# A change to a kernel

A Trainium2 kernel in raw Bass. Each change is traced through the code before it is run; then its result is given, and at the end why.

## The inputs

From the reference program:

~~~python
D_MODEL = 1024
BATCH = 1
SEQ = 1024
DEPTH = 1
DEC_BATCH = 1
DEC_SEQ = 64
PAST_LEN = 512
CHUNK = 64
D_CONV = 1024
CONV_W = 3
N_HEADS = 16
N_KV_HEADS = 4
HEAD_DIM = 64
GQA_GROUP = N_HEADS // N_KV_HEADS
WINDOW = 128
WINDOW_CHUNKS = WINDOW // CHUNK
ROPE_THETA = 10000.0
ATTN_SCALE = HEAD_DIM ** -0.5
N_EXPERTS = 64
TOP_K = 8
N_EXPERT_GROUPS = 8
TOPK_GROUPS = 4
D_EXPERT = 256
D_SHARED = 256
ROUTED_SCALE = 2.5
DISPATCH_BLOCK = 128
EPS = 1e-6
Q_DIM = N_HEADS * HEAD_DIM
KV_DIM = N_KV_HEADS * HEAD_DIM
SPLITS = (D_CONV, D_CONV, D_CONV, Q_DIM, KV_DIM, KV_DIM, D_MODEL, D_MODEL)
D_IN = sum(SPLITS)
kernel_name = 'hybrid_stream_conv_swa_moe_step'
_drawn_inputs = setup_inputs
def setup_inputs(seed: int = 0) -> dict:
    key = jax.random.key(seed)
    ks = jax.random.split(key, 24)
    def nrm(k, shape, s):
        return jax.random.normal(k, shape, jnp.float32) * s
    L = DEPTH
    return {
        'x_prompt': nrm(ks[0], (BATCH, SEQ, D_MODEL), 1.0),
        'x_sample': nrm(ks[1], (DEC_BATCH, DEC_SEQ, D_MODEL), 1.0),
        'cache_k': nrm(ks[2], (L, DEC_BATCH, WINDOW, N_KV_HEADS, HEAD_DIM), 1.0),
        'cache_v': nrm(ks[3], (L, DEC_BATCH, WINDOW, N_KV_HEADS, HEAD_DIM), 1.0),
        'state_conv': nrm(ks[4], (L, DEC_BATCH, CONV_W - 1, D_CONV), 1.0),
        'c_prompt': nrm(ks[5], (BATCH, D_MODEL), 1.0),
        'c_sample': nrm(ks[6], (DEC_BATCH, D_MODEL), 1.0),
        'w_ada': nrm(ks[7], (L, D_MODEL, 6 * D_MODEL), 0.5 * D_MODEL ** -0.5),
        'b_ada': nrm(ks[8], (L, 6 * D_MODEL), 0.02),
        'w_in': nrm(ks[9], (L, D_MODEL, D_IN), D_MODEL ** -0.5),
        'w_conv': nrm(ks[10], (L, CONV_W, D_CONV), CONV_W ** -0.5),
        'w_conv_out': nrm(ks[11], (L, D_CONV, D_MODEL), D_CONV ** -0.5),
        'w_attn_o': nrm(ks[12], (L, Q_DIM, D_MODEL), Q_DIM ** -0.5),
        'attn_sinks': nrm(ks[13], (L, N_HEADS), 0.5),
        'w_mix_out': nrm(ks[14], (L, D_MODEL, D_MODEL), D_MODEL ** -0.5),
        'w_router': nrm(ks[15], (L, D_MODEL, N_EXPERTS), D_MODEL ** -0.5),
        'router_bias': nrm(ks[16], (L, N_EXPERTS), 0.01),
        'w_exp_gate': nrm(ks[17], (L, N_EXPERTS, D_MODEL, D_EXPERT), D_MODEL ** -0.5),
        'w_exp_up': nrm(ks[18], (L, N_EXPERTS, D_MODEL, D_EXPERT), D_MODEL ** -0.5),
        'w_exp_down': nrm(ks[19], (L, N_EXPERTS, D_EXPERT, D_MODEL), D_EXPERT ** -0.5),
        'w_sh_gate': nrm(ks[20], (L, D_MODEL, D_SHARED), D_MODEL ** -0.5),
        'w_sh_up': nrm(ks[21], (L, D_MODEL, D_SHARED), D_MODEL ** -0.5),
        'w_sh_down': nrm(ks[22], (L, D_SHARED, D_MODEL), D_SHARED ** -0.5),
        'final_gain': 1.0 + nrm(ks[23], (D_MODEL,), 0.02),
    }
def setup_inputs(seed=0):
    import zlib
    import numpy as np
    out = dict(_drawn_inputs(seed))
    spreads = {}
    factors = {'attn_sinks': 8.0, 'final_gain': 2.904}
    for name, (base, spread) in spreads.items():
        noise = np.random.default_rng([zlib.crc32(name.encode()), seed]).standard_normal(out[name].shape)
        drawn = base * np.exp(spread * noise) if base else spread * noise
        out[name] = __import__('jax').numpy.asarray(drawn.astype(out[name].dtype))
    for name, factor in factors.items():
        out[name] = (out[name] * factor).astype(out[name].dtype)
    return out
~~~

## The kernel

This version passes the check below. Parts that the changes do not touch are left out, as marked.

~~~python
import numpy as np
import concourse.bass as bass
from concourse import mybir
from contextlib import ExitStack
F32 = mybir.dt.float32
F32R = mybir.dt.float32r
BF16 = mybir.dt.bfloat16
I32 = mybir.dt.int32
ALU = mybir.AluOpType
ACT = mybir.ActivationFunctionType
AX = mybir.AxisListType
P = 128
D = 1024
KT = D // P
SEQ = 1024
DEC = 64
TOK = SEQ + DEC
NT = -(-TOK // P)
PAST = 512
CHUNK = 64
# ... lines 21 to 24 left out
NE, TOPK, NG, GS, TOPG = 64, 8, 8, 8, 4
# ... lines 26 to 32 left out
NCH, CH = 4, TOK // 4
WIDE = 352
THIRDS = ((0, WIDE), (WIDE, 2 * WIDE), (2 * WIDE, TOK))
BLK = P
MAX_BLOCKS = NE + (TOK * TOPK - NE) // BLK
NBP = MAX_BLOCKS + 5
NCOL = NBP
NTHR = -(-TOK // BLK)
# ... lines 41 to 46 stand in the diff
C_IC = C_IP + P
C_VAL = C_IC + NCOL
C_THR = C_VAL + NT * TOPK
C_IB = C_THR + NTHR
C_LOW = C_IB + NBP
C_ROW = C_LOW + NG * NG
# ... lines 53 to 85 left out
def rows_of(t):
    return P if t < NT - 1 else TOK - (NT - 1) * P
class Program:
    def __init__(self, nc, I, O):
        self.nc, self.I, self.O = nc, I, O
# ... lines 91 to 111 left out
    def sb(self, name, shape, dt=F32):
        cm = self.nc.sbuf_tensor(name, shape, dt)
        t = cm.__enter__()
        self.live[name] = cm
        return t
# ... lines 117 to 129 left out
    def build(self):
        nc = self.nc
        self.live = {}
        with self.top:
            self.con = self.sb("con", [P, C_END])
            self.ident = self.con[:, C_ID:C_ID + P]
            self.modcol = self.sb("modcol", [P, 2, 16])
# ... lines 137 to 143 stand in the diff
            self.place_w = self.sb("place_w", [P, NCOL])
            self.place_x = self.sb("place_x", [P, NCOL], I32)
            self.blk_ord = self.sb("blk_ord", [1, NBP], I32)
            self.blk_split = self.sb("blk_split", [1, NBP], I32)
            self.ord_e = self.sb("ord_e", [1, NE], I32)
            self.blk_e = self.sb("blk_e", [1, NBP], I32)
            self.n_pairs = self.sb("n_pairs", [1, 1], I32)
            self.sinks = self.sb("sinks", [P, 16 + NQ])
            SHARED = DSH // P * (TOK + D)
# ... lines 153 to 155 left out
            self.sh_a = shared[:, 0:DSH // P * TOK].rearrange("p (f n) -> p f n", n=TOK)
            self.sh_wd = shared[:, DSH // P * TOK:SHARED].rearrange("p (f n) -> p f n", n=D)
            self.oT_lo = self.cT_hi = self.alias("early_late_r", [P, KT, TOK], F32R)
# ... lines 159 to 165 left out
            self.oT = early_late[:, 0:KT * TOK].rearrange("p (k n) -> p k n", k=KT)
# ... lines 167 to 169 left out
            self.h_lo, self.hT = self.both("hT", [P, KT, TOK])
            self.oT_hi, self.cT = self.both("third", [P, KT, TOK])
# ... lines 172 to 176 left out
            self.h_hi, self.mix_w = self.both("fourth", [P, KT, TOK])
# ... lines 178 to 189 left out
            self.mT_r, self.mT = self.both("mT", [P, KT, TOK])
# ... lines 191 to 205 left out
    def front(self):
        nc, I = self.nc, self.I
        S = self.sem
# ... lines 209 to 224 left out
        with ExitStack() as st:
# ... lines 226 to 260 left out
            with nc.Block() as block:
                @block.sync
                def _(sp):
# ... lines 264 to 305 left out
                    rows = self.mod_rows.rearrange("(g r c j) p -> c g r (j p)", g=2, r=3, c=4)
                    for c in range(4):
                        sp.dma_start(rows[c], mrow[32 * c:32 * c + 2, :, :]).then_inc(mod_stored, 16)
# ... lines 309 to 319 left out
                def _(pool):
                    def rows(t):
                        R = rows_of(t)
# ... lines 323 to 327 left out
                    for t in range(5):
                        rows(t)
                    for t in range(NT):
                        v = slice(t * P, t * P + rows_of(t))
                        if 5 <= t + 3 < NT:
                            rows(t + 3)
# ... lines 334 to 415 left out
                def _(dve):
                    link = self.link_of(dve, "dve")
                    def norm(t):
                        R = rows_of(t)
                        dve.wait_ge(sq, t + 1)
                        dve.tensor_scalar(m[:R, t:t + 1], ss[:R, t:t + 1], 1.0 / D, EPS, ALU.mult, ALU.add).then_inc(ms, 1)
# ... lines 422 to 425 left out
                        dve.tensor_scalar(xn[:R, t % 2, :], x[:R, t % 3, :], ri[:R, t:t + 1], None,
                                          ALU.mult).then_inc(xn_ready, 1)
# ... lines 428 to 436 left out
                    def row(rnd):
                        dve.wait_ge(ada_step, (rnd + 1) * KT)
                        dve.scalar_tensor_tensor(mrow[:, rnd, :], pm[:, :], one[:, rnd:rnd + 1], mrow[:, rnd, :],
                                                 ALU.add, ALU.add).then_inc(row_done, 1)
                    def rope(u):
# ... lines 442 to 450 left out
                        s = sin[:R, t, :].unsqueeze(1).to_broadcast([R, nh, HALF])
                        for half in range(2):
                            dve.tensor_tensor(tc[:, :, half, :], src[:, :, half, :], c, ALU.mult)
                            last = dve.tensor_tensor(ts[:, :, half, :], src[:, :, 1 - half, :], s, ALU.mult)
                        link(last)
                        dve.sem_inc(rot_done, 1)
                        for half, sign in enumerate((ALU.subtract, ALU.add)):
# ... lines 458 to 460 left out
                            else:
                                dst = rot[:R, u % 2, :].rearrange("p (h w s d) -> p h w s d", w=2, s=2, d=HALF)[:, :, :, half, :]
                                a, b = (v[:, :, half, :].unsqueeze(2).to_broadcast([R, nh, 2, HALF]) for v in (tc, ts))
                            last = dve.tensor_tensor(dst, a, b, sign)
                        link(last)
                        dve.sem_inc(roped, 1)
# ... lines 467 to 469 left out
                    def split_h(t):
                        v = slice(t * P, t * P + rows_of(t))
# ... lines 472 to 484 left out
                    dve.tensor_tensor(cT[:, :, 0:2].rearrange("p k g -> p g k"), c_ld[:, :, :], c_sg[:, :, :],
                                      ALU.mult).then_inc(c_silu, 1)
# ... lines 487 to 495 left out
                    dve.sem_inc(mod_col, 1)
# ... lines 497 to 520 left out
                    dve.tensor_scalar(self.sinks[:, 8:16], self.sinks[:, 0:8], -1.0, None, ALU.mult)
                @block.scalar
                def _(act):
# ... lines 524 to 531 left out
                    def norm(t):
                        R = rows_of(t)
                        act.wait_ge(x_loaded[t % 3], 16 * (t // 3 + 1))
                        link(act.activation(junk[:R, :], x[:R, t % 3, :], ACT.Square, accum_out=ss[:R, t:t + 1]))
                        act.sem_inc(sq, 1)
                        act.wait_ge(ms, t + 1)
                        act.activation(r[:R, t:t + 1], m[:R, t:t + 1], ACT.Sqrt).then_inc(rt, 1)
                    def evac(t):
                        g = int(t == NT - 1)
                        R = rows_of(t)
# ... lines 542 to 547 left out
                    def values(u):
                        cb, t = units[u]
                        R = rows_of(t)
# ... lines 551 to 562 left out
                    def heads(u):
                        cb, t = units[u]
                        R = rows_of(t)
# ... lines 566 to 603 left out
    def attention(self):
        nc, I = self.nc, self.I
        S = self.sem
        zero_set, zeroed = S("zero_set"), S("sums_zeroed")
# ... lines 608 to 625 left out
        with ExitStack() as st:
# ... lines 627 to 629 left out
            zero = sb("zero", [P, 256])
# ... lines 631 to 639 left out
            sc = [ps(f"at_s{i}", [P, 2, 512]) for i in range(2)]
            pT = ps("at_pT", [P, 2, 512])
            po = [ps(f"at_po{i}", [P, 512]) for i in range(2)]
            with nc.Block() as block:
                @block.sync
                def _(sp):
# ... lines 646 to 656 stand in the diff
                @block.tensor
                def _(pe):
                    def scores(u):
                        n, hf = units[u]
                        ks, w = keys(n)
# ... lines 662 to 684 left out
                    def values(u):
# ... lines 686 to 690 left out
                        for step in range(len(of[0])):
                            for g in range(2):
                                rows, at, j = of[g][step]
                                kv = (hf * 2 + g) * HD
                                last = pe.matmul(po[u % 2][g * HD:g * HD + HD, 0:2 * P].rearrange("p (h q) -> p h q", h=2), V2[rows, at, kv:kv + HD],
                                                 pt[rows, u % 2, :, j * P:(j + 1) * P], start=(step == 0), stop=(step == len(of[0]) - 1))
# ... lines 697 to 707 left out
                def _(dve):
                    link = self.link_of(dve, "dve")
                    def head(u):
# ... lines 711 to 716 left out
                        link(dve.scalar_tensor_tensor(nm[:, b2, :], m[:, b2, :], -SCALE, nsink[:, hf * 4:hf * 4 + 4], ALU.mult, ALU.min))
                        dve.tensor_tensor(ds_[:, b2, :], sink[:, hf * 4:hf * 4 + 4], nm[:, b2, :], ALU.add).then_inc(mx, 1)
                    def tail(u):
# ... lines 720 to 723 left out
                        link(dve.tensor_tensor(z[:, b2, :], rs[:, b2, :], es[:, b2, :], ALU.add))
                        link(dve.reciprocal(rz[:, b2, :], z[:, b2, :]))
                        dve.tensor_tensor(pr[:, b2, :, 0:w], pr[:, b2, :, 0:w],
                                          rz[:, b2, :].unsqueeze(2).to_broadcast([P, 4, w]), ALU.mult).then_inc(pn, 1)
# ... lines 728 to 734 left out
                def _(act):
# ... lines 736 to 748 left out
                    def evac(u):
# ... lines 750 to 754 left out
                        rows, cols = slice(0, min(w, P)), slice(0, 384 if w == 3 * CHUNK else 2 * P)
                        act.copy(pt[rows, u % 2, :, cols], pT[rows, :, cols]).then_inc(ev, 1)
# ... lines 757 to 770 left out
    def conv_branch(self):
        nc, I, O = self.nc, self.I, self.O
        S = self.sem
# ... lines 774 to 784 left out
        with ExitStack() as st:
# ... lines 786 to 790 left out
            rows, trow = self.cv_small[0:40, 0, :], self.cv_small[0:32, 1, :]
            wst = sb("cv_wst", [P, 40])
            cb = [sb(f"cv_c{i}", [P, TOK]) for i in range(2)]
# ... lines 794 to 798 left out
            def pieces(half):
                p = ph[half]
                at = 2 * WIDE
                return ((0, p[:, 0:2, 0:WIDE], 0, at), (at, p[:, 2, 0:SEQ - at], at, SEQ),
                        (SEQ + 2, p[:, 2, SEQ - at:TOK - at], SEQ, TOK))
            def cut(ap, n):
                return ap.rearrange("p (c n) -> p c n", n=WIDE) if n == 2 * WIDE else ap
            with nc.Block() as block:
                @block.sync
                def _(sp):
                    self.clear_old(sp)
                    def load(i, jj):
                        at = COLS[jj % 3] + jj // 3 * P
                        cols = slice(at, at + P) if isinstance(i, int) and i == 0 else bass.ds(i * 256 + at, P)
# ... lines 813 to 829 left out
                def _(pe):
                    pe.wait_ge(small, 32)
                    pe.transpose(ph[0][:, 0, 0:40], rows[:, :], self.ident[0:40, 0:40]).then_inc(st_t, 1)
# ... lines 833 to 852 left out
                def _(act):
# ... lines 854 to 856 left out
                    def step(i, last):
                        for jj in range(6):
                            s = jj // 3
                            act.wait_ge(job, i * 6 + (jj + 1))
                            if jj % 3 == 0:
                                act.wait_ge(x_read, i * 2 + (s + 1))
                                act.copy(cb[s][:, 0:2 * WIDE].rearrange("p (c n) -> p c n", n=WIDE), ph[(3 * s) % 2][:, 0:2, 0:WIDE])
                                act.copy(cb[s][:, 2 * WIDE:TOK], ph[(3 * s) % 2][:, 2, 0:TOK - 2 * WIDE]).then_inc(c_read, 1)
# ... lines 865 to 875 left out
                def _(dve):
                    own = S("cv_dve_link")
                    dve.sem_inc(x_read, 2)
                    dve.sem_inc(b_read, 2)
# ... lines 880 to 895 left out
                        def link(ins):
                            count[0] += 1
                            ins.then_inc(own, 1)
                            dve.wait_ge(own, i * PER + count[0])
# ... lines 900 to 934 left out
                    dve.sem_inc(tail_ready, 1)
    def branch(self, name, gate_at, out_name, x32, x_hi, x_lo):
        nc, I = self.nc, self.I
        S = self.sem
# ... lines 939 to 954 left out
        with ExitStack() as st:
# ... lines 956 to 960 left out
            def parts(v, o):
                at = 2 * WIDE
                return ((v[:, 0:at].rearrange("p (c n) -> p c n", n=WIDE), ph[o][:, 0:2, 0:WIDE]),
                        (v[:, at:TOK], ph[o][:, 2, 0:TOK - at]))
            with nc.Block() as block:
                @block.sync
                def _(sp):
                    self.clear_old(sp)
                    def load(o, i):
                        src, at = ((I["w_in"][0], gate_at), (I[out_name][0], 0))[o]
                        cols = bass.ds(i * P + at, P) if not isinstance(i, int) else slice(i * P + at, i * P + at + P)
# ... lines 972 to 1017 left out
                def _(act):
# ... lines 1019 to 1031 left out
                    act.sem_inc(sig, 1)
# ... lines 1033 to 1040 left out
                def _(dve):
# ... lines 1042 to 1045 left out
                    def step(i, last):
# ... lines 1047 to 1050 left out
                        dst = mT[:, bass.ds(i, 1), :].rearrange("p k n -> p (k n)")
                        out = dst if first else t
                        for (to, _), (gate, of) in zip(parts(out, 1), parts(t, 1)):
                            last_part = dve.tensor_tensor(to, gate, of, ALU.mult)
                        if first:
                            last_part.then_inc(y, 1)
                        else:
                            last_part.then_inc(summed, 1)
                            dve.wait_ge(summed, i + 1)
                            dve.tensor_tensor(dst, dst, t[:, :], ALU.add).then_inc(y, 1)
                        if not last:
                            split(1, i + 1)
                    dve.sem_inc(y, 1)
# ... lines 1064 to 1071 left out
    def mix_and_route(self):
        nc, I = self.nc, self.I
        S = self.sem
# ... lines 1075 to 1095 left out
        LATER = TOK - CH
        x_split = (third[:, 0:KT * LATER].rearrange("p (k n) -> p k n", k=KT), self.mT_r[:, :, CH:TOK])
# ... lines 1098 to 1105 left out
        with ExitStack() as st:
# ... lines 1107 to 1127 left out
            wg_at = NF * (TOK + D) + used[0]
# ... lines 1129 to 1153 left out
            cnt = sb("cnt", [NE, 1])
            over = sb("over", [NE, NTHR])
            nblk = sb("nblk", [NE, 1])
            nblkh = sb("nblkh", [NE, P], BF16)
            eh = sb("eh", [NE, 1], BF16)
# ... lines 1159 to 1165 stand in the diff
            ohw = sb("ohw", [NE, NE], BF16)
            ordf, chg = after_mix(NBP)[0:1], after_mix(NBP)[0:1]
            startc = sb("startc", [NE, 1])
            endc = sb("endc", [NE, 1])
            startr = after_mix(NE)
# ... lines 1171 to 1173 left out
            sloti, lo, hi = (after_mix(NT * 8).bitcast(I32) for _ in range(3))
# ... lines 1175 to 1190 left out
            with nc.Block() as block:
                @block.sync
                def _(sp):
# ... lines 1194 to 1196 left out
                    def stores(t):
                        R = rows_of(t)
# ... lines 1199 to 1202 left out
                    def weights(t):
                        R = rows_of(t)
                        sp.wait_ge(chosen, t + 1)
                        sp.dma_start(self.h2_rows[t * P:t * P + R, D:D + NE], wd[:R, t % 2, :]).then_inc(wd_stored[t % 2], 16)
                    for t in range(NT):
                        R = rows_of(t)
# ... lines 1209 to 1232 left out
                    for w in range(2):
                        e = sp.value_load(self.ord_e[0:1, w:w + 1], min_val=0, max_val=NE - 1)
                        src = [I[n][0][bass.ds(e, 1)].rearrange("e (p k) n -> p (e k n)", p=P) for n in ("w_exp_gate", "w_exp_up", "w_exp_down")]
# ... lines 1236 to 1242 left out
                def _(pe):
                    def mix(t):
                        R = rows_of(t)
# ... lines 1246 to 1257 left out
                    def trans(t):
                        R = rows_of(t)
# ... lines 1260 to 1266 left out
                    def logits(t):
                        R = rows_of(t)
# ... lines 1269 to 1343 left out
                def _(act):
                    link = self.link_of(act, "act")
                    def evac(t):
                        R = rows_of(t)
# ... lines 1348 to 1352 left out
                    def sigmoid(t):
                        R = rows_of(t)
# ... lines 1355 to 1361 left out
                    def split_m(t):
                        R = rows_of(t)
# ... lines 1364 to 1371 left out
                    for t in range(NT):
                        R = rows_of(t)
# ... lines 1374 to 1378 left out
                        act.sem_inc(sq, 1)
# ... lines 1380 to 1414 left out
                def _(pool):
# ... lines 1416 to 1423 left out
                    pool.indirect_dma_start(first_rows, None, self.h2_rows, bass.IndirectOffsetOnAxis(ap=place_x[:, 0:1], axis=0),
                                            bounds_check=TOK - 1, oob_is_err=False).then_inc(self.rows_gathered[0], 16)
                @block.vector
                def _(dve):
                    link = self.link_of(dve, "dve")
                    def norm(t):
                        R = rows_of(t)
# ... lines 1431 to 1436 left out
                        link(dve.tensor_tensor(v.rearrange("p (a n) -> p a n", a=2), pm[t % 2][:R, :, :],
                                               bc[:R, g, 0, :].rearrange("p (a n) -> p a n", a=2), ALU.mult))
                        dve.tensor_tensor(v, v, x[:R, t % 2, :], ALU.add).then_inc(x2_done, 1)
                        dve.wait_ge(sq, t + 1)
                        dve.tensor_scalar(m[:R, t:t + 1], ss[:R, t:t + 1], 1.0 / D, EPS, ALU.mult, ALU.add).then_inc(ms, 1)
# ... lines 1442 to 1446 left out
                        link(dve.scalar_tensor_tensor(h2[:R, t % 2, :], v, ri[:R, t:t + 1], bc[:R, g, 2, :], ALU.mult, ALU.mult))
                        dve.tensor_tensor(h2[:R, t % 2, :], h2[:R, t % 2, :], bc[:R, g, 1, :], ALU.add).then_inc(h2_ready, 1)
                    def choose(t):
                        dve.wait_ge(sig, t + 1)
                        link(dve.tensor_tensor(biased[:, :], score[:, t, :], bias[:, :], ALU.add))
# ... lines 1452 to 1454 left out
                        link(dve.tensor_tensor(gsc[:, :], top[:, :, 0], top[:, :, 1], ALU.add))
# ... lines 1456 to 1458 left out
                        link(dve.tensor_scalar(gneg[:, :], grep[:, :], 3e38, -1e30, ALU.is_lt, ALU.mult))
                        link(dve.tensor_tensor(masked[:, :].rearrange("p (g e) -> p g e", e=GS), biased[:, :].rearrange("p (g e) -> p g e", e=GS),
                                               gneg[:, :].unsqueeze(2).to_broadcast([P, NG, GS]), ALU.add))
# ... lines 1462 to 1467 left out
                        link(dve.tensor_tensor(v, mask[:, t, :], score[:, t, :], ALU.mult))
                        link(dve.tensor_reduce(wsum[:, t:t + 1], v, AX.X, ALU.add))
                        link(dve.reciprocal(rsum[:, t:t + 1], wsum[:, t:t + 1]))
                        dve.tensor_scalar(v, v, rsum[:, t:t + 1], ROUTED_SCALE, ALU.mult, ALU.mult).then_inc(chosen, 1)
# ... lines 1472 to 1474 left out
                    def silu(q):
                        c, f = units[q]
                        dve.wait_ge(sh_sig, q + 1)
                        dve.tensor_tensor(s_[:, q % 2, :], s_[:, q % 2, :], ph(q)[:, 0, 0:CH], ALU.mult).then_inc(sh_gated, 1)
                        dve.wait_ge(sh_gated, q + 1)
                        dve.tensor_tensor(a_[:, f, c * CH:(c + 1) * CH], s_[:, q % 2, :], ph(q)[:, 1, 0:CH], ALU.mult).then_inc(sh_done, 1)
# ... lines 1481 to 1484 left out
                    def split_m(t):
                        R = rows_of(t)
# ... lines 1487 to 1520 left out
                    dve.sem_inc(mask_ready, 1)
# ... lines 1522 to 1524 left out
                    link(dve.tensor_reduce(nblk[:, :], over[:, :], AX.X, ALU.add))
                    link(dve.tensor_scalar(nblk[:, :], nblk[:, :], 1.0, None, ALU.max))
                    link(dve.tensor_scalar(size[:, :], nblk[:, :], float(NE), con[0:NE, C_ROW:C_ROW + 1], ALU.mult, ALU.subtract))
                    dve.tensor_copy(bcol[:, :], size[:, 0:1].to_broadcast([NE, NE])).then_inc(size_ready, 1)
                    dve.tensor_copy(nblkh[:, :], nblk[:, 0:1].to_broadcast([NE, P])).then_inc(nblk_ready, 1)
# ... lines 1530 to 1537 stand in the diff
                    dve.tensor_scalar(lessh[:, :], porow[:, :], ordc[:, 0:1], None, ALU.is_gt).then_inc(less_ready, 1)
                    dve.wait_ge(start_done, 1)
                    dve.wait_ge(ranked, 1)
                    link(dve.tensor_scalar(startr[:, :], psr[:, :], float(-BLK), KEY0, ALU.mult, ALU.add))
                    for t0, t1 in ((0, 8), (8, NT)):
                        last = dve.tensor_tensor(key[:, t0:t1, :], startr[:, :].unsqueeze(1).to_broadcast([P, t1 - t0, NE]),
                                                 pt[:, t0 // 8, 0:(t1 - t0) * NE].rearrange("p (t e) -> p t e", e=NE), ALU.subtract)
                    link(last)
                    link(dve.tensor_tensor(key[:, :, :], key[:, :, :], mask[:, :, :], ALU.mult))
# ... lines 1547 to 1549 left out
                    link(dve.tensor_scalar(sloti[:, :], key8[:, :, :].rearrange("p t j -> p (t j)"), -1.0, KEY0, ALU.mult, ALU.add))
                    dve.tensor_single_scalar(lo[:, :], sloti[:, :], P - 1, ALU.bitwise_and)
# ... lines 1552 to 1555 left out
                    link(dve.tensor_tensor(endc[:, :], startc[:, :], nblk[:, :], ALU.add))
                    link(dve.tensor_scalar(nbi[:, :], pst[0:1, 0:1], 1.0, None, ALU.add))
                    dve.tensor_copy(self.ord_e[:, :], small[0:1, exp_at:exp_at + NE]).then_inc(order_known, 1)
                    link(dve.tensor_scalar(cmpb[:, :], con[0:NE, C_IB:C_IB + NBP], startc[:, 0:1], None, ALU.is_ge))
                    dve.sem_inc(cmp_ready, 1)
# ... lines 1561 to 1567 left out
                    def one_hots(t):
# ... lines 1569 to 1572 left out
                        dve.tensor_tensor(hp[:, ring, :], con[:, C_IP:C_IP + P].unsqueeze(1).to_broadcast([P, TOPK, P]),
                                          lof[:, each].unsqueeze(2).to_broadcast([P, TOPK, P]), ALU.is_equal)
                        dve.tensor_tensor(hc[:, ring, :], con[:, C_IC:C_IC + NCOL].unsqueeze(1).to_broadcast([P, TOPK, NCOL]),
                                          hif[:, each].unsqueeze(2).to_broadcast([P, TOPK, NCOL]), ALU.is_equal).then_inc(equal, 1)
# ... lines 1577 to 1586 left out
                    link(dve.tensor_scalar(miss[:, :], tabf[:, :], 0.0, NOWHERE, ALU.is_equal, ALU.mult))
                    link(dve.scalar_tensor_tensor(tabf[:, :], tabf[:, :], -1.0, miss[:, :], ALU.add, ALU.add))
# ... lines 1589 to 1591 left out
                    link(dve.tensor_scalar(ordf[:, :], pblk[:, 0, :], -1.0, None, ALU.add))
# ... lines 1593 to 1596 left out
                    link(dve.tensor_scalar(ordf[:, :], ordf[:, :], 1.0, None, ALU.add))
                    link(dve.scalar_tensor_tensor(chg[:, :], ordf[:, :], float(NE), chg[:, :], ALU.is_lt, ALU.mult))
                    dve.tensor_tensor(self.blk_split[:, :], chg[:, :], ordf[:, :], ALU.mult)
                    for q in range(len(units) - 2, len(units)):
                        silu(q)
    def experts(self):
        nc, I, O = self.nc, self.I, self.O
# ... lines 1604 to 1610 stand in the diff
            S, ("cb_eps", "cb_scaled", "cb_tail_sum", "cb_gated", "cb_x3", "cb_root", "cb_out"))
        flat = self.mod_rows.rearrange("r p -> (r p)")
        rows_gathered, y_stored = self.rows_gathered, [self.kept_sem(f"ex_y_stored{i}") for i in range(2)]
        sp_turn = S("ex_sp_turn")
        idx, turn = S("ex_index"), S("ex_turn")
        transposed = S("ex_transposed")
        x_hi, x_lo = S("ex_x_hi"), S("ex_x_lo")
        gu_hi, gu_lo, dn_hi, dn_lo = S("ex_gu_hi"), S("ex_gu_lo"), S("ex_dn_hi"), S("ex_dn_lo")
# ... lines 1619 to 1627 left out
        with ExitStack() as st:
# ... lines 1629 to 1642 left out
            ixx = [sb(f"ex_index_gather{i}", [P, 1], I32) for i in range(2)]
            ixy = [sb(f"ex_index_scatter{i}", [P, 1], I32) for i in range(2)]
# ... lines 1645 to 1658 left out
            sums = [cb_room[:, t * D:(t + 1) * D] for t in range(NT)]
# ... lines 1660 to 1668 left out
            def table(eng, t, at, top):
                return eng.value_load(t[0:1, bass.ds(at, 1)], min_val=0, max_val=top)
            def gu_piece(part, slot, q):
                k = slice(2 * q, 2 * q + 2)
                return wgu[part][:, bass.ds(slot, 1), k, :].rearrange("p s k (a n) -> p (s a) k n", a=2)
            def gu_raw(slot, q):
                v = stage_gu[:, bass.ds(slot, 1), :].rearrange("p s (a k n) -> p (s a) k n", a=2, k=KT)
                return v[:, :, 2 * q:2 * q + 2, :]
            def dn_piece(part, slot, j):
                v = wdn[part][:, bass.ds(slot, 1), :].rearrange("p s (f n) -> p (s f) n", f=NF)
                return v[:, :, j * 512:(j + 1) * 512]
            def dn_raw(slot, j):
                v = stage_dn[:, bass.ds(slot, 1), :].rearrange("p s (f n) -> p (s f) n", f=NF)
                return v[:, :, j * 512:(j + 1) * 512]
            with nc.Block() as block:
                @block.sync
                def _(sp):
# ... lines 1686 to 1688 left out
                    def load(p, e, slot):
                        src = srcs[p][bass.ds(e, 1)].rearrange("e (p k) n -> p (e k n)", p=P)
                        if p < 2:
                            dst = stage_gu[:, bass.ds(slot, 1), p * PIECE:(p + 1) * PIECE].rearrange("p s n -> p (s n)")
                        else:
                            dst = stage_dn[:, bass.ds(slot, 1), :].rearrange("p s n -> p (s n)")
                        sp.dma_start(dst, src).then_inc(w_loaded[p], 16)
                    def wait(sem, value):
                        sp.wait_ge(sem, value)
                        sp.sem_inc(sp_turn, 1)
# ... lines 1699 to 1703 left out
                    with sp.Fori(0, NE - 2) as i:
                        e = expert(i + 2)
                        wait(gu_lo, i * 4 + 4)
                        for p in range(2):
                            wait(w_loaded[p], i * 16 + 32)
                            load(p, e, i % 2)
                        wait(dn_lo, i * 2 + 2)
                        wait(w_loaded[2], i * 16 + 32)
                        load(2, e, i % 2)
                    def put(dst, src):
                        sp.dma_start(dst, src).then_inc(ahead, 16)
# ... lines 1715 to 1719 left out
                    put(x2[NT - 1][:DEC, :], self.x2_rows[SEQ:TOK, :])
                    sp.wait_ge(gu_lo, NE * NQ4)
                    def x2_rows(t):
                        sp.dma_start(x2[t], self.x2_rows[t * P:(t + 1) * P, :]).then_inc(x2_loaded[t], 16)
                    AHEAD = 3
                    for t in range(AHEAD):
                        x2_rows(t)
# ... lines 1727 to 1736 stand in the diff
                        R = rows_of(t)
                        dst = O["y_prompt"][0, t * P:(t + 1) * P, :] if t < NT - 1 else O["y_sample"][0]
                        sp.wait_ge(o_ready, t + 1)
                        sp.dma_start(dst, out_rows[:R, t % 3, :]).then_inc(o_stored[t % 3], 16)
                    for i in range(3):
                        sp.wait_ge(o_stored[i], 16 * (NT // 3))
                @block.gpsimd
                def _(pool):
                    m = pairs_of(pool)
                    def wait(sem, value):
                        pool.wait_ge(sem, value)
                        pool.sem_inc(turn, 1)
                    def gather(o):
# ... lines 1750 to 1758 stand in the diff
                    def weight(o, b):
                        e = table(pool, self.blk_e, b, NE - 1)
                        pool.tensor_copy(place_w[:, bass.ds(b, 1)], xr[o][:, bass.ds(e + D, 1)]).then_inc(weights, 1)
                    def index(t, b):
                        pool.tensor_copy(t[:, :], place_x[:, bass.ds(b, 1)]).then_inc(idx, 1)
                    index(ixx[1], 1)
                    pool.memset(xr[1][:, :], 0.0).then_inc(filled, 1)
                    pool.wait_ge(idx, 1)
                    pool.wait_ge(filled, 1)
                    gather(1)
                    pool.sem_inc(idx, 1)
                    index(ixy[0], 0)
                    for o in range(2):
                        pool.dma_start(landed[:, o:o + 1], self.h2_rows[0:1, 0:1]).then_inc(y_stored[o], 16)
                    pool.memset(eps[:, :], EPS).then_inc(eps_set, 1)
                    for o in range(2):
                        pool.wait_ge(rows_gathered[o], 16)
                        index(ixx[o], 2 + o)
                        weight(o, o)
                        pool.wait_ge(idx, 4 + o)
                        pool.wait_ge(weights, 1 + o)
                        pool.wait_ge(transposed, 2 + 2 * o)
                        gather(o)
                    pool.wait_ge(rows_gathered[0], 32)
                    index(ixx[0], 4)
                    weight(0, 2)
                    pool.wait_ge(idx, 6)
                    with pool.Fori(0, m - 1) as q:
                        for o in range(2):
# ... lines 1788 to 1794 stand in the diff
                            index(ixy[1 - o], q * 2 + (1 + o))
                            wait(idx, q * 4 + (8 + 2 * o))
# ... lines 1797 to 1812 stand in the diff
                    m = pairs_of(pe)
                    def rows(o, landed, lo_value):
                        pe.wait_ge(rows_gathered[o], landed)
                        for r in range(2):
                            if lo_value is not None:
                                pe.wait_ge(x_lo, lo_value + r)
# ... lines 1819 to 1821 left out
                    def gates(b, ordinal, slot):
                        for k in range(KT):
# ... lines 1824 to 1827 left out
                            for a, c in PASSES:
                                w = wgu[c][:, bass.ds(slot, 1), k, :].rearrange("p s n -> p (s n)")
# ... lines 1830 to 1837 left out
                    def downs(b, ordinal):
                        slot = ordinal % 2
                        pe.wait_ge(h_lo, b + 3)
                        for j in range(2):
                            pe.wait_ge(dn_lo, ordinal * 2 + (j + 1))
                            pe.wait_ge(y_ready, b * 2 + (j + 5))
                            for f in range(NF):
                                for a, c in PASSES:
                                    w = wdn[c][:, bass.ds(slot, 1), f * D + j * 512:f * D + (j + 1) * 512].rearrange("p s n -> p (s n)")
# ... lines 1847 to 1849 left out
                    def last_sums(t):
                        R = rows_of(t)
# ... lines 1852 to 1866 left out
                    pe.sem_inc(y_ready, 6)
                    pe.sem_inc(down, 4)
                    rows(0, 16, None)
                    gates(0, 0, 0)
                    rows(1, 16, 3)
# ... lines 1872 to 1874 left out
                    def step(b, next_rows=None):
                        ordinal = table(pe, self.blk_ord, b + 1, NE - 1)
                        gates(b + 1, ordinal, ordinal % 2)
                        if next_rows is not None:
                            rows(*next_rows)
# ... lines 1880 to 1890 left out
                def _(act):
# ... lines 1892 to 1912 left out
                    def y_out(o, b, landed):
                        act.wait_ge(y_stored[o], landed)
# ... lines 1915 to 1953 left out
                    for t in range(NT):
                        R = rows_of(t)
                        act.wait_ge(x3, t + 1)
                        link(act.activation(junk[:R, :], sums[t][:R, :], ACT.Square, accum_out=ss[:R, t:t + 1]))
                        act.activation(r[:R, t:t + 1], ss[:R, t:t + 1], ACT.Sqrt, bias=eps[:R, 0:1], scale=1.0 / D).then_inc(rt, 1)
                @block.vector
                def _(dve):
# ... lines 1961 to 1976 left out
                    def silu(b):
                        dve.wait_ge(sig_done, b + 1)
                        dve.wait_ge(weights, b + 1)
                        dve.scalar_tensor_tensor(s_[:, :], s_[:, :], place_w[:, bass.ds(b, 1)], pgu[:, 0:DE],
                                                 ALU.mult, ALU.mult).then_inc(silu_done, 1)
                        dve.wait_ge(silu_done, b + 1)
                        dve.tensor_tensor(s_[:, :], s_[:, :], pgu[:, DE:2 * DE], ALU.mult).then_inc(hidden, 1)
# ... lines 1984 to 1986 left out
                    dve.sem_inc(x_lo, 2)
                    dve.sem_inc(h_lo, 2)
# ... lines 1989 to 2019 left out
                    def out(t):
# ... lines 2021 to 2025 left out
                        dve.scalar_tensor_tensor(out_rows[:R, t % 3, :], sums[t][:R, :], ri[:R, t:t + 1], gain[:R, :],
                                                 ALU.mult, ALU.mult).then_inc(o_ready, 1)
                    dve.wait_ge(ahead, 16 * 4)
                    gate = [g2b[:, g, :].unsqueeze(1).to_broadcast([P, NF, D]) for g in range(2)]
                    dve.tensor_tensor(wd_prompt[:, :, :], sh_wd[:, :, :], gate[0], ALU.mult).then_inc(scaled, 1)
                    dve.wait_ge(scaled, 1)
                    dve.tensor_tensor(sh_wd[:, :, :], sh_wd[:, :, :], gate[1], ALU.mult).then_inc(scaled, 1)
# ... lines 2033 to 2054 left out
    for name, value in inputs.items():
# ... lines 2056 to 2062 left out
~~~

## The check

Each version is built for the chip and then run in the instruction-level simulator with its race detector on. The run must end, and the outputs must be finite and agree with the reference within bounds. A version can fail by a data race, a semaphore race, a deadlock, NaN or inf, wrong values, a read of memory that it has not written, or a refusal by the build. The simulator fills memory that was never written with NaN and refuses most reads of bytes that still belong to an earlier tile. The race detector takes semaphore waits and drains, with what follows from them, as order. Queue order serves between TensorE's matmuls and transposes, except in the row-tile case below; on another engine it does not order a compute instruction's write after an earlier compute instruction's read, whatever the distance. It also counts as data races, when nothing orders them, two engines on one PSUM bank and 32-partition quadrant, reads included; two matmuls from different row tiles of one tiling mode into one bank and quadrant; and two Pool instructions in which different Q7 cores both read or both write the same 16 partitions, the cores being counted from each operand's start partition. A wait on an engine's compute instruction covers its earlier compute instructions. Most reads of SBUF or PSUM bytes last written under another tensor's name are refused, padding included.

## Change 1, to the kernel above

~~~diff
--- before.py
+++ after.py
@@ -41,6 +41,7 @@
 KEY0 = 32768.0
 NOWHERE = float(1 << 20)
 SH1, SC1, G1, SH2, SC2, G2 = range(6)
+SPREAD = 25
 C_ID = 0
 C_TRI = C_ID + P
 C_IP = C_TRI + P
@@ -137,7 +138,7 @@
             self.mod_rows = nc.dram_tensor("mod_rows", (96, P), F32, kind="Internal").ap()
             self.h2_rows = nc.dram_tensor("h2_rows", (TOK, D + NE), F32, kind="Internal").ap()
             self.x2_rows = nc.dram_tensor("x2_rows", (TOK, D), F32, kind="Internal").ap()
-            self.sum_rows = nc.dram_tensor("sum_rows", (TOK, D), F32, kind="Internal").ap()
+            self.sum_rows = [nc.dram_tensor(f"sum_rows_{n}", (TOK, D), F32, kind="Internal").ap() for n in ("even", "odd")]
             self.loaded_con = self.kept_sem("loaded_con")
             self.stored = self.kept_sem("stored")
             self.n_stored = 0
@@ -646,11 +647,12 @@
                     self.clear_old(sp)
                     self.load_ahead(sp, I["w_in"][0], slice(C_GA, C_GA + P), self.branch_w["at"])
                     sp.wait_ge(zero_set, 1)
-                    for t in range(NT):
-                        R = rows_of(t)
-                        sp.dma_start(self.sum_rows[t * P:t * P + R, :].rearrange("r (a n) -> r a n", n=256),
-                                     zero[:R, :].unsqueeze(1).to_broadcast([R, D // 256, 256])).then_inc(zeroed, 16)
-                    sp.wait_ge(zeroed, 16 * NT)
+                    for rows in self.sum_rows:
+                        for t in range(NT):
+                            R = rows_of(t)
+                            sp.dma_start(rows[t * P:t * P + R, :].rearrange("r (a n) -> r a n", n=256),
+                                         zero[:R, :].unsqueeze(1).to_broadcast([R, D // 256, 256])).then_inc(zeroed, 16)
+                    sp.wait_ge(zeroed, 16 * 2 * NT)
                 @block.gpsimd
                 def _(pool):
                     pool.memset(zero[:, :], 0.0).then_inc(zero_set, 1)
@@ -1159,7 +1161,7 @@
             size = sb("rt_size", [NE, 1])
             bcol, above = after_mix(NE)[0:NE], after_mix(NE)[0:NE]
             rnk = sb("rt_place", [NE, 1])
-            back = sb("rt_back", [NE, 1])
+            back = sb("rt_back", [NE, 1], I32)
             ordc = sb("ordc", [NE, 1])
             lessh = sb("lessh", [NE, NE], BF16)
             nbi = sb("rt_nbi", [1, 1], I32)
@@ -1530,8 +1532,9 @@
                     dve.wait_ge(size_rows, 1)
                     link(dve.tensor_scalar(above[:, :], prow[:, :], size[:, 0:1], None, ALU.is_gt))
                     link(dve.tensor_reduce(rnk[:, :], above[:, :], AX.X, ALU.add))
-                    link(dve.tensor_scalar(back[:, :], rnk[:, :], -2.0, float(2 * NE - 1), ALU.mult, ALU.add))
-                    link(dve.scalar_tensor_tensor(ordc[:, :], rnk[:, :], 2.0, back[:, :], ALU.mult, ALU.min))
+                    link(dve.tensor_scalar(back[:, :], rnk[:, :], float(SPREAD), None, ALU.mult))
+                    link(dve.tensor_single_scalar(back[:, :], back[:, :], NE - 1, ALU.bitwise_and))
+                    link(dve.tensor_copy(ordc[:, :], back[:, :]))
                     dve.tensor_copy(bcol[:, :], ordc[:, 0:1].to_broadcast([NE, NE])).then_inc(order_ready, 1)
                     dve.tensor_scalar(ohw[:, :], con[0:NE, C_IB:C_IB + NE], ordc[:, 0:1], None, ALU.is_equal).then_inc(order_ready, 1)
                     dve.wait_ge(order_rows, 1)
@@ -1604,7 +1607,7 @@
         S = self.sem
         NF = DE // P
         w_loaded = self.first_w
-        filled, ahead, all_stored = S("ex_filled"), S("cb_ahead"), S("cb_all_stored")
+        filled, ahead, even_stored = S("ex_filled"), S("cb_ahead"), S("cb_even_stored")
         x2_loaded = [S(f"cb_x2_{t}") for t in range(NT - 1)]
         sum_loaded, o_stored = [S(f"cb_y{t}") for t in range(NT)], [S(f"cb_st{i}") for i in range(3)]
         eps_set, scaled, tail_sum, gated, x3, rt, o_ready = map(
@@ -1727,10 +1730,10 @@
                     for t in range(AHEAD, AHEAD + 2):
                         sp.wait_ge(tail_sum, t - AHEAD + 1)
                         x2_rows(t)
-                    sp.wait_ge(all_stored, 1)
+                    sp.wait_ge(even_stored, 1)
                     for t in range(NT):
                         R = rows_of(t)
-                        sp.dma_start(sums[t][:R, :], self.sum_rows[t * P:t * P + R, :]).then_inc(sum_loaded[t], 16)
+                        sp.dma_start(sums[t][:R, :], self.sum_rows[0][t * P:t * P + R, :]).then_inc(sum_loaded[t], 16)
                         if AHEAD + 2 + t < NT - 1:
                             x2_rows(AHEAD + 2 + t)
                     for t in range(NT):
@@ -1750,9 +1753,9 @@
                         pool.indirect_dma_start(xr[o][:, :], None, self.h2_rows, bass.IndirectOffsetOnAxis(ap=ixx[o][:, 0:1], axis=0),
                                                 bounds_check=TOK - 1, oob_is_err=False).then_inc(rows_gathered[o], 16)
                     def scatter(o, landed_before, value):
-                        wait(y_stored[1 - o], landed_before)
+                        wait(y_stored[o], landed_before)
                         wait(y_ready, value)
-                        pool.indirect_dma_start(self.sum_rows, bass.IndirectOffsetOnAxis(ap=ixy[o][:, 0:1], axis=0),
+                        pool.indirect_dma_start(self.sum_rows[o], bass.IndirectOffsetOnAxis(ap=ixy[o][:, 0:1], axis=0),
                                                 y[o][:, :, :].rearrange("p a n -> p (a n)"), None,
                                                 bounds_check=TOK - 1, oob_is_err=False,
                                                 compute_op=ALU.add).then_inc(y_stored[o], 16)
@@ -1788,7 +1791,7 @@
                             wait(transposed, q * 4 + (2 * o + 6))
                             wait(weights, q * 2 + (3 + o))
                             gather(o)
-                            scatter(o, q * 16 + (16 + 16 * o), q * 4 + (2 * o + 8))
+                            scatter(o, q * 16 + 16, q * 4 + (2 * o + 8))
                             wait(rows_gathered[1 - o], q * 16 + (32 + 16 * o))
                             index(ixx[1 - o], q * 2 + (5 + o))
                             weight(1 - o, q * 2 + (3 + o))
@@ -1797,16 +1800,25 @@
                     scatter(0, m * 16, m * 4 + 4)
                     index(ixy[1], m * 2 - 1)
                     wait(idx, m * 4 + 3)
-                    scatter(1, m * 16 + 16, m * 4 + 6)
+                    scatter(1, m * 16, m * 4 + 6)
                     wait(rows_gathered[0], m * 16 + 16)
                     wait(rows_gathered[1], m * 16 + 16)
                     wait(y_stored[0], m * 16 + 16)
+                    pool.sem_inc(even_stored, 1)
                     wait(y_stored[1], m * 16 + 16)
-                    pool.sem_inc(all_stored, 1)
                     pool.wait_ge(ahead, 16 * 4)
+                    def add_odd(t):
+                        R = rows_of(t)
+                        pool.wait_ge(sum_loaded[t], 16)
+                        pool.dma_start(sums[t][:R, :], self.sum_rows[1][t * P:t * P + R, :], accum_op=ALU.add).then_inc(sum_loaded[t], 16)
+                    ODD_AHEAD = 3
+                    for t in range(ODD_AHEAD):
+                        add_odd(t)
                     for t in range(NT):
+                        if t + ODD_AHEAD < NT:
+                            add_odd(t + ODD_AHEAD)
                         v = sums[t][:rows_of(t), :]
-                        pool.wait_ge(sum_loaded[t], 16)
+                        pool.wait_ge(sum_loaded[t], 32)
                         pool.tensor_tensor(v, v, g2b[:rows_of(t), int(t == NT - 1), :], ALU.mult).then_inc(gated, 1)
                 @block.tensor
                 def _(pe):
~~~

### Trace

**Step 1. The hunks in order.**
- `SPREAD = 25`: a constant.
- `self.sum_rows` becomes a list of two DRAM tensors, even and odd, each (TOK, D).
- The attention Block zeroes both; `zeroed` now reaches 16·2·NT.
- `back` becomes I32 [64,1].
- The expert order: `back = 25*rnk`, then AND 63, then a copy to `ordc`.
- `all_stored` is renamed `even_stored`, and SP loads `sum_rows[0]` into `sums[t]` after it.
- `scatter(o, …)` waits on `y_stored[o]` instead of `y_stored[1 - o]`, and targets `sum_rows[o]`. Its values change in the loop and tail.
- In the tail, `even_stored` is raised before the wait on `y_stored[1]`. `add_odd` adds odd rows by an accumulating DMA, and the multiply waits for `sum_loaded[t]` at 32.

**Step 2. Zeroing.** NT = ceil(1088/128) = 9. Both lists give 18 DMAs, so 18·16 = 288 = `16 * 2 * NT`. `rows[t*P:t*P+R]` covers rows 0..1087 with R = 64 at t = 8. Every byte of both tensors is written before an accumulate reads it. Closed by `sp.wait_ge(zeroed, 16 * 2 * NT)`.

**Step 3. Is the new order a permutation, and are the operands legal?** `size = 64*nblk - row` separates ties, so `rnk` takes 0..63 once each. 25 is odd, so 25·r mod 64 is one-to-one: r=0→0, r=1→25, r=2→50, r=3→11, r=41→1, r=63→1575 mod 64 = 39. The largest product, 1575, is exact in fp32 and int32. The AND takes int32 in and out, the form `lo` already uses on `sloti`. Each of the three instructions is wrapped in `link`, so the in-place AND follows the write and the copy follows the AND. `ordc` is fp32, fully written before `bcol` and `ohw` read it. The consumers shown treat `ordc` only as an ordinal. The order is sound.

**Step 4. Counts of `y_stored`.** Each of the two semaphores starts with one 16 from the `landed` DMA. In trip q, scatter(o) waits for 16q+16: the initial DMA plus q earlier scatters of the same parity. Trip 0 needs 16, trip 1 needs 32, the last trip q = m-2 needs 16(m-1). The tail waits m·16 for both, which is 16 + 16(m-1), and afterwards m·16+16. So accumulates into one tensor are serial, and the opposite parity writes another DRAM tensor. No two DMAs on one `y_stored` are in flight together. Deadlock does not appear, and each semaphore value has one meaning.

**Step 5. What else did the removed wait protect?** The old scatter(o) held the Pool until the preceding scatter of the other parity had landed. Just after it in the body stands `index(ixy[1 - o], q * 2 + (1 + o))`, which writes `ixy[1-o]` with `pool.tensor_copy(t[:, :], …)`. The scatter of the other parity names that buffer as its offsets: `IndirectOffsetOnAxis(ap=ixy[o][:, 0:1], axis=0)`. Question: does anything still put that scatter's end before the overwrite?

Trip q=0, o=0: scatter(0) of block 0 is issued with `ixy[0]`. `index(ixy[1], 1)` follows; no scatter has used `ixy[1]`, so this one is clear.

Trip q=0, o=1: the waits are `transposed` ≥ 8, `weights` ≥ 4, gather(1), then `y_stored[1]` ≥ 16, which the initial DMA meets, and `y_ready` ≥ 10. Then scatter(1) of block 1, `rows_gathered[0]` ≥ 48, and `index(ixy[0], 2)`. In the old code scatter(1) waited for `y_stored[0]` ≥ 32, that is, block 0's scatter had landed. That wait is gone.

**Step 6. Do the remaining waits imply it?** `y_ready` starts at 6 and gains two per block, so 10 means that ACT has written blocks 0 and 1. `y_out(o, b, landed)` waits on `y_stored[o]`; for block 1 this is `y_stored[1]`, not `y_stored[0]`. Block 2's `y_out`, which would need block 0's scatter for `y[0]`, is not implied. `rows_gathered[0]` ≥ 48 is trip 0's gather(0), issued before scatter(0). The Trainium skill's DMA page says that DMAs through one engine are not ordered and that the completion semaphore is the ordering available, so this gather proves nothing about the scatter. `transposed` and `weights` concern gathered rows and Pool copies.

One weaker cover exists: `wait(idx, q*4+8)` waits on a Pool copy later in the queue than scatter(0). It covers the Pool's earlier instructions. It would order an offset read made by the Pool as it issues, but not a read charged to the DMA until its completion. Which one the race detector takes is not on the printed lines. The `ixx` code holds each offset buffer until `rows_gathered` arrives, and the two-deep `ixy` was held until `y_stored`, as for a buffer that the DMA owns while in flight.

**Step 7. Middle and last.** At q=10, o=0, `index(ixy[1], 21)` follows waits reaching only `y_stored[0]` ≥ 176 and `y_ready` ≥ 48; scatter of block 19 may be in flight. In the tail, scatter(0) then `index(ixy[1], m*2-1)` has the same opening against the loop's last scatter(1). The gap repeats on nearly every block.

**Step 8. Tail of the experts Block.** Pool raises `even_stored` after `y_stored[0]` = m·16+16, so SP's even loads follow all even accumulates. `add_odd` is issued after `wait(y_stored[1], m*16+16)`, and waits `sum_loaded[t]` ≥ 16 before its accumulate, so the read-modify-write follows the plain load. The multiply waits for 32. An accumulating DMA belongs on GpSimd, as it is. t runs 0..2 ahead, then 3..8: each tile is added once. SP's even loads may now overlap the last odd scatter; whether `cb_room` shares bytes with `y[1]` is in left-out lines, so that stays undecided.

**Step 9. Weighing.** Values, counts, zeroing and the odd sum hold. The fault met first is the write of `ixy[1-o]` with the other parity's scatter possibly still using those offsets, at q=0, o=1. Its one doubt is whether the offsets are counted as read at issue, where the `idx` wait would cover them. The forecast is a data race on the scatter index buffer.

Verdict before the run: it fails with a data race (chance of passing: 30 in 100).

### Result

The version failed with a data race.

~~~text
RaceCondition: Single-core race (core 0)
WRITE(ex_index_scatter0) without proper synchronization with prior op READ(ex_index_scatter0) that updates ex_y_stored0 to 32, but this WRITE only waited on ex_y_stored0 >= 16 since its last clear or decrement (21 increments before that are not counted).
Prior Instruction I-7813 :  PL DMACopy out=[dt.float32@sum_rows_even_set:[[1024, 1088], [1, 1024]]] in=[dt.float32@ex_y0_set:[[1024, 128], [1, 1024]], dt.int32@ex_index_scatter0_set:[[1, 128], [1, 1]], R[Pool_val_1087_7811]] queue=qPoolDynamic mode=Copy oob_is_err=False cce_op=AluOpType.add single_packet=False ant_dge_precooked=False  update:S[ex_y_stored0]+=16
Current Instruction I-7907 :  PL TensorCopy out=[dt.int32@ex_index_scatter0_set:[[1, 128], [1, 1]]] in=[dt.int32@place_x_set:R[Pool_tmp_7912][[136, 128], [1, 1]]]  update:S[ex_index]++1
~~~

## Trying a fix

Steps 5 and 7 found it. `ex_index_scatter0` is `ixy[0]`: I-7907, `index(ixy[1 - o], …)` at o=1, counted only `y_stored[0]` ≥ 16, while block 0's scatter, I-7813, raises it to 32. Both reload places need the opposite parity's landed count.

~~~diff
--- before.py
+++ after.py
@@ -1796,7 +1796,9 @@
                             index(ixx[1 - o], q * 2 + (5 + o))
                             weight(1 - o, q * 2 + (3 + o))
+                            wait(y_stored[1 - o], q * 16 + (16 + 16 * o))
                             index(ixy[1 - o], q * 2 + (1 + o))
                             wait(idx, q * 4 + (8 + 2 * o))
                     scatter(0, m * 16, m * 4 + 4)
+                    wait(y_stored[1], m * 16)
                     index(ixy[1], m * 2 - 1)
                     wait(idx, m * 4 + 3)
~~~

At o=0 parity 1 has q scatters, hence 16q+16; at o=1 parity 0 has q+1, hence 16q+32; the tail needs 16m. Every counted scatter is already issued, so no wait can deadlock, and the next increment of each semaphore follows the wait. Opposite scatters can still overlap. The extra `turn` increments look harmless. What remains is a fault hidden in the combine, such as the accumulating DMA or bytes of `cb_room`; that weighs moderately. Chance of passing: 84 in 100.

The patched version stopped with an error in the simulator.

~~~text
RuntimeError: Attempt to update semaphore #105 cb_y0 in software dma but it must start at 0 and instead its value is 16
~~~

### A second try, on top of the first

The first fault is gone: the run no longer names `ex_index_scatter0` and stops on a fault it hid. `cb_y0` is `sum_loaded[0]`. SP's `dma_start(sums[t][:R, :], self.sum_rows[0]…)` raises it to 16, which is the message's value; `add_odd(0)` waits for that 16, then hands the same semaphore to a DMA issued from Pool. A software DMA needs a semaphore that is 0 at its first use, as the Trainium skill's DMA page also asks. The change's `.then_inc(sum_loaded[t], 16)` in `add_odd` set this off, for all nine tiles. The repair supplies semaphores used by `add_odd` alone. Four suffice: `add_odd(t + 3)` is issued after tile t-1 has been waited for, so no two accumulates in flight share one. `y_stored` already shows `kept_sem` serving Pool DMAs here.

~~~diff
--- before.py
+++ after.py
@@ -1611,4 +1611,5 @@
         x2_loaded = [S(f"cb_x2_{t}") for t in range(NT - 1)]
         sum_loaded, o_stored = [S(f"cb_y{t}") for t in range(NT)], [S(f"cb_st{i}") for i in range(3)]
+        odd_added = [self.kept_sem(f"cb_odd{i}") for i in range(4)]
         eps_set, scaled, tail_sum, gated, x3, rt, o_ready = map(
             S, ("cb_eps", "cb_scaled", "cb_tail_sum", "cb_gated", "cb_x3", "cb_root", "cb_out"))
@@ -1813,5 +1814,5 @@
                         R = rows_of(t)
                         pool.wait_ge(sum_loaded[t], 16)
-                        pool.dma_start(sums[t][:R, :], self.sum_rows[1][t * P:t * P + R, :], accum_op=ALU.add).then_inc(sum_loaded[t], 16)
+                        pool.dma_start(sums[t][:R, :], self.sum_rows[1][t * P:t * P + R, :], accum_op=ALU.add).then_inc(odd_added[t % 4], 16)
                     ODD_AHEAD = 3
                     for t in range(ODD_AHEAD):
@@ -1821,5 +1822,5 @@
                             add_odd(t + ODD_AHEAD)
                         v = sums[t][:rows_of(t), :]
-                        pool.wait_ge(sum_loaded[t], 32)
+                        pool.wait_ge(odd_added[t % 4], 16 * (t // 4 + 1))
                         pool.tensor_tensor(v, v, g2b[:rows_of(t), int(t == NT - 1), :], ALU.mult).then_inc(gated, 1)
                 @block.tensor
~~~

Each new semaphore starts at 0 and only Pool DMAs raise it. Tiles 0, 4 and 8 share index 0 and are waited for at 16, 32 and 48; each next increment follows the earlier wait. The plain load is still awaited at 16 before the accumulate. The new risk is four more semaphores against the supply, or a left-out rule of `kept_sem`; a further hidden fault in the combine is possible but less likely. Chance of passing: 80 in 100.

The patched version passed the check.

The run confirms both patches together: the refill waits, the four `odd_added` semaphores and the `SPREAD` order pass; the patched version was not run on a chip. The two accumulates can still overlap, so the change is kept. The price is that the following `gather(1 - o)` is issued only once that parity's last scatter has landed. The refill wait in the tail was never tested apart from the loop's. That `kept_sem` was needed rather than `S` is not shown.

## Why change 1 failed

The deciding rule for the first fault comes from the message: the race detector counts an indirect DMA's offset read as open until that DMA's completion increment. The intervening wait on `idx` does not cover it. Before the change the offsets were protected by `wait(y_stored[1 - o], landed_before)` inside `scatter`, which came ahead of the refill.

The second run gives another rule: a semaphore that a software DMA raises must be 0 when the first such DMA uses it. Waiting for SP's load before reusing its semaphore orders the data but guarantees that the value is not 0.

Whether the first fault does harm on a chip is not shown: none of the runs printed here was made on one.

The trace in hindsight. Step 5 decided it, asking what else the removed wait protected. Steps 2 to 4 hold, and the patched version ran the `SPREAD` order of step 3 to its end.

The first result settles the doubt of steps 6 and 9 about when the offset read ends.

Step 8 checked the order of the two DMAs on `sum_loaded[t]` and their count, but not which kind of DMA raised it first; the second run refused that sharing. Step 9's statement that the odd sum holds was therefore false for the version as written. Its open point about `cb_room` rested on left-out lines, and the patched version met no fault there.

To carry over. When a wait on an indirect DMA's completion is moved to another semaphore, list every buffer the old wait released, the offset buffer included, and check that each refill still follows that DMA's completion. Give a DMA issued from Pool a semaphore that is still 0 when the first such DMA uses it: no other DMA and no engine may have left it raised.
